# A change to a kernel

A Trainium2 kernel in Tile for eight cores. Each change is traced through the code before it is run; then its result is given, and at the end why.

## The inputs

From the reference program:

~~~python
D_MODEL = 2048
BATCH = 1
SEQ = 512
DEPTH = 1
EXPAND = 2
D_MIX = EXPAND * D_MODEL
W_CONV = D_MIX // 2
W_ATTN = D_MIX - W_CONV
HEAD_DIM = 128
N_HEADS = W_ATTN // HEAD_DIM
CONV_WIDTH = 31
Q_BLOCK = 128
LN_EPS = 1e-5
DN_ALPHA = (2.0 * DEPTH) ** 0.25
DN_BETA = (8.0 * DEPTH) ** -0.25
SPLIT_SIZES = (
    W_CONV,
    W_CONV,
    W_CONV,
    W_ATTN,
    W_ATTN,
    W_ATTN,
    N_HEADS,
    W_ATTN,
)
D_IN = sum(SPLIT_SIZES)
kernel_name = "hybrid_conformer_conv_fox_attn_deepnorm"
_drawn_inputs = setup_float32
def setup_float32(seed: int = 0) -> dict:
    key = jax.random.key(0)
    ks = jax.random.split(key, 12)
    x = jax.random.normal(ks[0], (BATCH, SEQ, D_MODEL), jnp.float32)
    w_in = jax.random.normal(ks[1], (D_MODEL, D_IN), jnp.float32) * D_MODEL ** -0.5
    b_small = 0.02 * jax.random.normal(ks[2], (D_IN,), jnp.float32)
    b_forget = 2.0 + 2.0 * jax.random.uniform(ks[3], (N_HEADS,), jnp.float32)
    f_off = sum(SPLIT_SIZES[:6])
    b_in = b_small.at[f_off:f_off + N_HEADS].set(b_forget)
    w_dw = jax.random.normal(ks[4], (CONV_WIDTH, W_CONV), jnp.float32) * CONV_WIDTH ** -0.5
    b_dw = 0.02 * jax.random.normal(ks[5], (W_CONV,), jnp.float32)
    g_conv_norm = 1.0 + 0.05 * jax.random.normal(ks[6], (W_CONV,), jnp.float32)
    b_conv_norm = 0.02 * jax.random.normal(ks[7], (W_CONV,), jnp.float32)
    w_out = jax.random.normal(ks[8], (D_MIX, D_MODEL), jnp.float32) * (D_MIX ** -0.5) * DN_BETA
    b_out = 0.02 * jax.random.normal(ks[9], (D_MODEL,), jnp.float32)
    g_post = 1.0 + 0.05 * jax.random.normal(ks[10], (D_MODEL,), jnp.float32)
    b_post = 0.02 * jax.random.normal(ks[11], (D_MODEL,), jnp.float32)
    return {"x": x, "w_in": w_in, "b_in": b_in, "w_dw": w_dw, "b_dw": b_dw,
            "g_conv_norm": g_conv_norm, "b_conv_norm": b_conv_norm,
            "w_out": w_out, "b_out": b_out, "g_post": g_post, "b_post": b_post}
def setup_float32(seed=0):
    import zlib
    import numpy as np
    out = dict(_drawn_inputs(seed))
    spreads = {}
    factors = {'b_dw': 8.0, 'g_conv_norm': 7.41, 'b_conv_norm': 28.145, 'b_out': 3.336, 'b_post': 2.912}
    for name, (base, spread) in spreads.items():
        noise = np.random.default_rng([zlib.crc32(name.encode()), seed]).standard_normal(out[name].shape)
        drawn = base * np.exp(spread * noise) if base else spread * noise
        out[name] = __import__('jax').numpy.asarray(drawn.astype(out[name].dtype))
    for name, factor in factors.items():
        out[name] = (out[name] * factor).astype(out[name].dtype)
    return out
def setup_inputs():
    return {k: jnp.asarray(v).astype(jnp.bfloat16) for k, v in setup_float32(0).items()}
~~~

## The kernel

This version passes the check below.

~~~python
import math
import concourse.bass as bass
from concourse.libnrt import PhysicalAddress, get_dma_mask_from_physical, logical_to_physical_core_id
from concourse import mybir
F32 = mybir.dt.float32
BF16 = mybir.dt.bfloat16
ALU = mybir.AluOpType
ACTF = mybir.ActivationFunctionType
AX = mybir.AxisListType
ENG = mybir.EngineType
GROUPS = [list(range(8))]
ALL = ("core_a", "core_b", "hbm")
D = 2048
S = 512
EPS = 1e-5
ALPHA = 2.0 ** 0.25
SCALE = 1.0 / math.sqrt(128.0)
NB = 5
NT = 31 - 4 * NB
def input_shard_spec():
    return {
        "w_dw": (None, ALL),
        "b_dw": (ALL,),
        "g_conv_norm": (ALL,),
        "b_conv_norm": (ALL,),
        "w_out": (None, ALL),
        "b_out": (ALL,),
    }
def kernel(tc, ins, outs):
    nc = tc.nc
    x, w_in, b_in = ins["x"], ins["w_in"], ins["b_in"]
    w_dw, w_out = ins["w_dw"], ins["w_out"]
    out = outs[0]
    x2 = x[0]
    with (
        tc.sbuf_pool(name="big", bufs=1) as big,
        tc.sbuf_pool(name="work", bufs=2) as work,
        tc.tile_pool(name="dram", bufs=1, space=bass.MemoryType.DRAM) as dpool,
        tc.psum_pool(name="ps", bufs=1) as ps,
    ):
        sched = tc.manual_schedule(engines={ENG.PE, ENG.Activation, ENG.DVE, ENG.Pool, ENG.SP})
        sched.__enter__()
        wu = big.tile([128, S], BF16, name="wu")
        nc.vector.memset(wu[:], 0.0)
        xT = big.tile([128, 16, S], BF16, name="xT", tag="B")
        def load_xT(r0, c):
            nc.sync.dma_start_transpose(out=xT[:, c * 4:c * 4 + 4, r0:r0 + 256],
                                        in_=x2[r0:r0 + 256, c * 512:c * 512 + 512])
        load_xT(0, 0)
        pid = nc.sync.partition_id()
        pidp = nc.gpsimd.partition_id()
        pida = nc.scalar.partition_id()
        ident = big.tile([128, 128], BF16, name="ident")
        nc.gpsimd.memset(ident[:], 0.0)
        nc.gpsimd.affine_select(out=ident[:], in_=ident[:], compare_op=ALU.not_equal, fill=1.0, base=0,
                                pattern=[[-1, 128]], channel_multiplier=1)
        negmask = big.tile([128, 128], BF16, name="negmask")
        nc.gpsimd.memset(negmask[:], 0.0)
        nc.gpsimd.affine_select(out=negmask[:], in_=negmask[:], compare_op=ALU.is_ge, fill=-1e30, base=0,
                                pattern=[[-1, 128]], channel_multiplier=1)
        tri = big.tile([128, 128], BF16, name="tri")
        nc.gpsimd.memset(tri[:], 1.0)
        nc.gpsimd.affine_select(out=tri[:], in_=tri[:], compare_op=ALU.is_ge, fill=0.0, base=0,
                                pattern=[[1, 128]], channel_multiplier=-1)
        onesb = big.tile([128, 128], BF16, name="onesb")
        nc.gpsimd.memset(onesb[:], 1.0)
        sel_conv = big.tile([31, 4, NB], BF16, name="sel_conv")
        nc.gpsimd.memset(sel_conv[:], 0.0)
        nc.gpsimd.affine_select(out=sel_conv[:], in_=sel_conv[:], compare_op=ALU.not_equal, fill=1.0, base=-30,
                                pattern=[[1, 4], [4, NB]], channel_multiplier=1)
        OFF = dict(gv=0, gg=2048, gc=4096, q=6144, k=8192, v=10240, ga=12304)
        w3 = w_in[:, :].rearrange("(k p) c -> p k c", p=128)
        W = {}
        def load_w(name, parts=2, eng=nc.sync, pid=pid, which=None):
            wd = 258 if name == "v" else 256
            if name not in W:
                W[name] = big.tile([128, 16, wd], BF16, name="w_" + name, tag="w", bufs=4)
            t = W[name]
            n = 16 // parts
            for j in which or range(parts):
                eng.dma_start(out=t[:, j * n:(j + 1) * n, 0:256],
                              in_=w3[:, j * n:(j + 1) * n, bass.ds(pid * 256 + OFF[name], 256)])
            if name == "v":
                nc.sync.dma_start(out=t[:, :, 256:258], in_=w3[:, :, bass.ds(pid * 2 + 12288, 2)])
        rows = big.tile([128, 256], BF16, name="rows")
        nc.vector.memset(rows[:], 0.0)
        wd_sb = big.tile([31, 256], BF16, name="wd_sb")
        bvf = big.tile([128, 258], BF16, name="bvf")
        bsec = b_in[0:12288].rearrange("(s c) -> s c", c=2048)
        nc.gpsimd.dma_start(out=rows[0:6, :], in_=bsec[:, bass.ds(pidp * 256, 256)])
        nc.gpsimd.dma_start(out=rows[6:7, :], in_=b_in[bass.ds(pidp * 256 + 12304, 256)].unsqueeze(0))
        for i, nm in enumerate(("b_dw", "g_conv_norm", "b_conv_norm")):
            nc.gpsimd.dma_start(out=rows[7 + i:8 + i, :], in_=ins[nm][:].unsqueeze(0))
        nc.gpsimd.dma_start(out=wd_sb[:], in_=w_dw[:, :])
        nc.gpsimd.dma_start(out=rows[10:10 + NT, :], in_=w_dw[0:NT, :])
        load_w("gg", 4, nc.scalar, pida, (0,))
        load_xT(256, 0)
        load_w("gv", 4, which=(0,))
        for c in range(1, 4):
            load_xT(0, c)
            load_w("gg", 4, which=(c,))
            load_xT(256, c)
            load_w("gv", 4, which=(c,))
        load_w("v", 4)
        nc.sync.dma_start(out=bvf[:, 0:256], in_=b_in[bass.ds(pid * 256 + 10240, 256)].partition_broadcast(128))
        nc.sync.dma_start(out=bvf[:, 256:258], in_=b_in[bass.ds(pid * 2 + 12288, 2)].partition_broadcast(128))
        load_w("q")
        wo = big.tile([128, 32, 256], BF16, name="wo")
        wo3 = w_out[:, :].rearrange("(k p) c -> p k c", p=128)
        pvec = big.tile([128, 3, 256], BF16, name="pvec")
        def mm_tile():
            return ps.tile([128, S], F32, name="mm", tag="mm", bufs=4)
        def s_tile():
            return ps.tile([128, S], F32, name="pS", tag="S", bufs=2)
        warm = s_tile()
        for _ in range(8):
            nc.tensor.matmul(warm[:], lhsT=wu[:, 0:128], rhs=wu[:], start=True, stop=True)
        pgg = [mm_tile() for _ in range(2)]
        pgv = [mm_tile() for _ in range(2)]
        def glu_mm(name, p, s0, s1, k0=0, k1=16):
            for kk in range(k0, k1):
                for ct in range(2):
                    nc.tensor.matmul(p[ct][:, s0:s1], lhsT=W[name][:, kk, ct * 128:(ct + 1) * 128],
                                     rhs=xT[:, kk, s0:s1], start=kk == 0 and s0 == 0, stop=kk == 15 and s1 == S)
        for c in range(4):
            glu_mm("gg", pgg, 0, 256, 4 * c, 4 * c + 4)
            glu_mm("gg", pgg, 256, 512, 4 * c, 4 * c + 4)
            if c < 3:
                glu_mm("gv", pgv, 0, 512, 4 * c, 4 * c + 4)
        colv = big.tile([128, 2, 10 + NT], F32, name="colv")
        hcol = big.tile([128, 2, 10 + NT], F32, name="hcol")
        qcol = big.tile([128, 2, 10 + NT], F32, name="qcol")
        def col_vectors():
            pc = ps.tile([128, 2, 128], BF16, name="pc", tag="sm", bufs=1)
            for ct in range(2):
                nc.tensor.transpose(pc[:, ct, :], rows[:, ct * 128:(ct + 1) * 128], ident[:])
            nc.vector.tensor_copy(colv[:], pc[:, :, 0:10 + NT])
            nc.vector.tensor_scalar(hcol[:], colv[:], 0.5, None, ALU.mult)
            nc.vector.tensor_scalar(qcol[:], colv[:], 0.25, None, ALU.mult)
        w4 = big.tile([128, 8 * NB], F32, name="w4")
        mask32 = big.tile([128, 32], F32, name="mask32")
        wst = big.tile([128, 8 * NB, 32], BF16, name="wst")
        def dw_weights():
            w4p = ps.tile([128, 8, NB], F32, name="w4p", tag="sm", bufs=1)
            for j in range(4):
                for g in range(8):
                    nc.tensor.matmul(w4p[32 * j:32 * j + 32, g, :], lhsT=wd_sb[:, 32 * g:32 * g + 32],
                                     rhs=sel_conv[:, j, :], start=True, stop=True, tile_position=(0, 32 * j))
            nc.vector.tensor_scalar(w4[:], w4p[:].rearrange("p a b -> p (a b)"), 0.5, None, ALU.mult)
            nc.vector.tensor_reduce(mask32[:], ident[:].rearrange("p (j c) -> p c j", j=4), AX.X, ALU.add)
        def proj_steps(name, ct, done):
            box = []
            def step(kk):
                if kk == 0:
                    box.append(mm_tile())
                p = box[0]
                nc.tensor.matmul(p[:], lhsT=W[name][:, kk, ct * 128:(ct + 1) * 128], rhs=xT[:, kk, :],
                                 start=kk == 0, stop=kk == 15)
                if kk == 15:
                    done(p)
            return [lambda kk=kk: step(kk) for kk in range(16)]
        def run(steps):
            for f in steps:
                f()
        u = big.tile([128, 2, 544], BF16, name="u")
        nc.gpsimd.memset(u[:, :, 0:32], 0.0)
        tg = []
        def glu_tanh():
            for ct in range(2):
                t = work.tile([128, S], F32, name="tg")
                nc.scalar.activation(t[:], pgg[ct][:], ACTF.Tanh, bias=hcol[:, ct, 1:2], scale=0.5)
                nc.vector.tensor_scalar(t[:], t[:], 1.0, None, ALU.add)
                tg.append(t)
        u_d = dpool.tile([256, 544], BF16, name="u_d")
        u4 = big.tile([128, 8, 540], BF16, name="u4", tag="U")
        col_vectors()
        glu_tanh()
        glu_mm("gv", pgv, 0, 512, 12, 14)
        dw_weights()
        glu_mm("gv", pgv, 0, 512, 14, 16)
        for ct in range(2):
            nc.vector.scalar_tensor_tensor(u[:, ct, 32:544], pgv[ct][:], colv[:, ct, 0:1], tg[ct][:], ALU.add, ALU.mult)
            nc.gpsimd.dma_start(out=u_d[ct * 128:(ct + 1) * 128, :], in_=u[:, ct, :])
        for j in range(4):
            nc.gpsimd.dma_start(out=u4[32 * j:32 * j + 32, :, :],
                                in_=u_d[:, 4 - j:544 - j].rearrange("(g c) s -> c g s", c=32))
        load_w("k", 2, nc.gpsimd, pidp)
        nc.gpsimd.dma_start(out=pvec[:, 0, :], in_=ins["b_out"][:].partition_broadcast(128))
        for i, nm in enumerate(("g_post", "b_post")):
            nc.gpsimd.dma_start(out=pvec[:, 1 + i, :], in_=ins[nm][bass.ds(pidp * 256, 256)].partition_broadcast(128))
        xr = big.tile([128, 3, 256], BF16, name="xr")
        nc.gpsimd.dma_start(out=xr[:], in_=x2[0:384, bass.ds(pidp * 256, 256)].rearrange("(t p) c -> p t c", p=128))
        xr3 = big.tile([64, 2, 256], BF16, name="xr3")
        nc.gpsimd.dma_start(out=xr3[:], in_=x2[384:512, bass.ds(pidp * 256, 256)].rearrange("(t p) c -> p t c", p=64))
        c_sb = big.tile([128, 2, S], F32, name="c_sb", tag="U2")
        taps = [(t, ct) for t in range(NT) for ct in range(2)]
        def conv_taps(n):
            for _ in range(n):
                t, ct = taps.pop(0)
                src, w = u[:, ct, 2 + t:2 + t + S], hcol[:, ct, 10 + t:11 + t]
                if t == 0:
                    nc.vector.tensor_scalar(c_sb[:, ct, :], src, w, colv[:, ct, 7:8], ALU.mult, ALU.add)
                else:
                    nc.vector.scalar_tensor_tensor(c_sb[:, ct, :], src, w, c_sb[:, ct, :], ALU.mult, ALU.add)
        conv_taps(2)
        sst = big.tile([128, 8], F32, name="sst")
        srecv = big.tile([128, 8, 8], F32, name="srecv")
        y = {}
        yg = {}
        yga = big.tile([128, 2, 8, S], BF16, name="yga")
        ygc = big.tile([128, 2, 8, S], BF16, name="ygc")
        for i, nm in enumerate(("a0", "a1", "c0", "c1")):
            y[nm] = big.tile([128, S], BF16, name="y_" + nm)
            yg[nm] = (yga, ygc)[i // 2][:, i % 2]
        nc.gpsimd.tensor_tensor(wst[:], w4[:].unsqueeze(2).to_broadcast([128, 8 * NB, 32]),
                                    mask32[:].unsqueeze(1).to_broadcast([128, 8 * NB, 32]), ALU.mult)
        cctx = tc.collective(replica_groups=GROUPS, shared_outs=[srecv[:], yga[:], ygc[:]], sems=7, stream="y")
        cc = cctx.__enter__()
        vS = big.tile([128, 4, 256], BF16, name="vS")
        fl = big.tile([128, 2, 4], F32, name="fl")
        for st in range(4):
            p = mm_tile()
            for kk in range(16):
                nc.tensor.matmul(p[:, 0:258], lhsT=xT[:, kk, st * 128:(st + 1) * 128], rhs=W["v"][:, kk, :],
                                 start=kk == 0, stop=kk == 15)
            nc.vector.tensor_tensor(vS[:, st, :], p[:, 0:256], bvf[:, 0:256], ALU.add)
            nc.vector.tensor_tensor(fl[:, :, st], p[:, 256:258], bvf[:, 256:258], ALU.add)
            if st < 3:
                conv_taps((2, 2, 3)[st])
        fa = big.tile([128, 8], F32, name="fa")
        fl2 = fl[:].rearrange("p h t -> p (h t)")
        nc.vector.scalar_tensor_tensor(fa[:], fl2, -1.0, fl2, ALU.mult, ALU.max)
        nc.scalar.activation(fa[:], fa[:], ACTF.Exp, scale=-1.0)
        nc.scalar.activation(fa[:], fa[:], ACTF.Ln, bias=1.0)
        conv_taps(2)
        lf = big.tile([128, 8], F32, name="lf")
        nc.vector.scalar_tensor_tensor(lf[:], fl2, 0.0, fa[:], ALU.min, ALU.subtract)
        lsp = big.tile([128, 3, 8], BF16, name="lsp")
        for i in range(3):
            nc.vector.tensor_copy(lsp[:, i, :], lf[:])
            if i < 2:
                nc.vector.tensor_tensor(lf[:], lf[:], lsp[:, i, :], ALU.subtract)
        qT = big.tile([128, 2, S], BF16, name="qT")
        kT = big.tile([128, 2, S], BF16, name="kT")
        qb0 = big.tile([128, 1], F32, name="qb0")
        nc.vector.tensor_scalar(qb0[:], colv[:, 0, 3:4], SCALE, None, ALU.mult)
        def q_done(h):
            if h == 0:
                return lambda p: nc.scalar.activation(qT[:, 0, :], p[:], ACTF.Identity, bias=qb0[:], scale=SCALE)
            return lambda p: nc.vector.tensor_scalar(qT[:, h, :], p[:], colv[:, h, 3:4], SCALE, ALU.add, ALU.mult)
        def k_done(h):
            if h == 0:
                return lambda p: nc.scalar.activation(kT[:, 0, :], p[:], ACTF.Identity, bias=colv[:, 0, 4:5], scale=1.0)
            return lambda p: nc.vector.tensor_scalar(kT[:, h, :], p[:], colv[:, h, 4:5], None, ALU.add)
        run(proj_steps("q", 0, q_done(0)))
        pcum = ps.tile([128, 24], F32, name="pcum", tag="sm", bufs=1)
        nc.tensor.matmul(pcum[:], lhsT=tri[:], rhs=lsp[:].rearrange("p i x -> p (i x)"), start=True, stop=False)
        lsv = lsp[:].rearrange("p i (h t) -> p (i h) t", t=4)
        for t in range(3):
            nc.tensor.matmul(pcum[:].rearrange("p (x t) -> p x t", t=4)[:, :, t + 1:4], lhsT=onesb[:],
                             rhs=lsv[:, :, t:t + 1].to_broadcast([128, 6, 3 - t]), start=False, stop=t == 2)
        cumr = big.tile([128, 8], F32, name="cumr")
        nc.vector.tensor_reduce(cumr[:], pcum[:].rearrange("p (i x) -> p x i", i=3), AX.X, ALU.add)
        cum_d = dpool.tile([8, 128], F32, name="cum_d")
        nc.sync.dma_start(out=cum_d[:, :].rearrange("a b -> b a"), in_=cumr[:])
        cumb = big.tile([128, 2, S], F32, name="cumb", tag="K")
        nc.sync.dma_start(out=cumb[:].rearrange("p h s -> p (h s)"),
                          in_=cum_d[:, :].rearrange("a b -> (a b)").partition_broadcast(128))
        load_w("ga", 8)
        load_w("gc", 8)
        conv_taps(len(taps))
        run(proj_steps("k", 0, k_done(0)))
        cumd = big.tile([128, 2, S], F32, name="cumd", tag="CD")
        for h in range(2):
            nc.gpsimd.tensor_tensor(cumd[:, h, :].rearrange("p (t k) -> p t k", t=4),
                                    cumb[:, h, :].rearrange("p (t k) -> p t k", t=4),
                                    negmask[:].unsqueeze(1).to_broadcast([128, 4, 128]), ALU.subtract)
        cbq = big.tile([128, 4, S], BF16, name="cbq", tag="C")
        cq = cbq[:, 2:4]
        for ct in range(2):
            p = mm_tile()
            for b in range(NB):
                for g4 in range(4):
                    g = ct * 4 + g4
                    nc.tensor.matmul(p[32 * g4:32 * g4 + 32, :], lhsT=wst[:, g * NB + b, :],
                                     rhs=u4[:, g, 28 - 4 * b:28 - 4 * b + S], start=b == 0, stop=b == NB - 1,
                                     tile_position=(0, 32 * g4))
            nc.vector.tensor_tensor(c_sb[:, ct, :], p[:], c_sb[:, ct, :], ALU.add)
            nc.scalar.activation(cq[:, ct, :], c_sb[:, ct, :], ACTF.Square)
        nc.vector.tensor_tensor(cbq[:, 0, :], c_sb[:, 0, :], c_sb[:, 1, :], ALU.add)
        nc.vector.tensor_tensor(cbq[:, 1, :], cq[:, 0, :], cq[:, 1, :], ALU.add)
        tres = big.tile([128, 3, 256], F32, name="tres")
        tres3 = big.tile([64, 2, 256], F32, name="tres3")
        G = {}
        held = {}
        def gate_done(name, ct):
            def f(p):
                held[name, ct] = p
            return f
        def gate_a(ct):
            t = work.tile([128, S], F32, name="tg")
            nc.scalar.activation(t[:], held["ga", ct][:], ACTF.Tanh, bias=hcol[:, ct, 6:7], scale=0.5)
            if ct == 0:
                zb = work.tile([128, S], F32, name="vb")
                nc.scalar.activation(zb[:], held["ga", ct][:], ACTF.Identity, bias=colv[:, ct, 6:7], scale=1.0)
                G["z"] = zb
            G[ct] = t
        def gate_b():
            g = big.tile([128, S], F32, name="g_ga0", tag="m3")
            nc.vector.scalar_tensor_tensor(g[:], G[0][:], 1.0, G["z"][:], ALU.add, ALU.mult)
            G[0] = g
        SEND = dict(a0=1, c0=2, a1=3, c1=4)
        def send_y(nm, lo=0, hi=S):
            sem = cc.sems[SEND[nm] + (2 if lo else 0)]
            inc = cc.remote_dma_broadcast_einops(yg[nm][:, :, lo:hi], y[nm][:, lo:hi], remote_sem=sem,
                                                 repeat="R p s -> S p R s")
            cc.wait_inc(sem, inc, acquire=[yg[nm][:, :, lo:hi]])
        fill = proj_steps("q", 1, q_done(1)) + proj_steps("k", 1, k_done(1))
        for ct in range(2):
            for nm in ("ga", "gc"):
                fill += proj_steps(nm, ct, gate_done(nm, ct))
        def fl_(n):
            for _ in range(n):
                if fill:
                    fill.pop(0)()
        def conv_stats():
            p = ps.tile([128, 8], F32, name="pst", tag="sm", bufs=1)
            for i in range(2):
                for st in range(4):
                    nc.tensor.matmul(p[:, i * 4 + st:i * 4 + st + 1], lhsT=cbq[:, i, st * 128:(st + 1) * 128],
                                     rhs=onesb[:, 0:1], start=True, stop=True)
            nc.vector.tensor_copy(sst[:], p[:])
        cn = {}
        mr = big.tile([128, 2, 4], F32, name="mr")
        mr_d = dpool.tile([8, 128], F32, name="mr_d")
        mb = big.tile([128, 2, S], F32, name="mb", tag="m0")
        def conv_moments():
            tot, lo, e2 = (big.tile([128, w], F32, name=nm) for nm, w in (("ctot", 8), ("clo", 4), ("ce2", 4)))
            nc.vector.tensor_reduce(tot[:], srecv[:].rearrange("p r j -> p j r"), AX.X, ALU.add)
            nc.vector.tensor_scalar(mr[:, 0, :], tot[:, 0:4], 1.0 / D, None, ALU.mult)
            nc.vector.tensor_scalar(e2[:], tot[:, 4:8], 1.0 / D, None, ALU.mult)
            nc.vector.tensor_tensor(lo[:], mr[:, 0, :], mr[:, 0, :], ALU.mult)
            nc.vector.tensor_tensor(e2[:], e2[:], lo[:], ALU.subtract)
            nc.vector.tensor_scalar(e2[:], e2[:], 0.0, EPS, ALU.max, ALU.add)
            nc.scalar.activation(e2[:], e2[:], ACTF.Sqrt)
            nc.vector.reciprocal(mr[:, 1, :], e2[:])
            nc.sync.dma_start(out=mr_d[:, :].rearrange("a b -> b a"), in_=mr[:].rearrange("p a b -> p (a b)"))
            nc.sync.dma_start(out=mb[:].rearrange("p a s -> p (a s)"),
                              in_=mr_d[:, :].rearrange("a b -> (a b)").partition_broadcast(128))
            for j in (3, 2, 1, 0):
                nc.sync.dma_start(out=wo[:, j * 8:(j + 1) * 8, :], in_=wo3[:, j * 8:(j + 1) * 8, :])
        def conv_norm_a():
            for ct in range(2):
                d = c_sb[:, ct, :]
                nc.gpsimd.tensor_tensor(d, d, mb[:, 0, :], ALU.subtract)
                nc.gpsimd.tensor_tensor(d, d, mb[:, 1, :], ALU.mult)
        def conv_norm_b(ct):
            d = c_sb[:, ct, :]
            t = work.tile([128, S], F32, name="tg")
            nc.scalar.activation(t[:], d, ACTF.Tanh, bias=hcol[:, ct, 9:10], scale=hcol[:, ct, 8:9])
            nc.gpsimd.tensor_scalar(d, d, qcol[:, ct, 8:9], qcol[:, ct, 9:10], ALU.mult, ALU.add)
            cn[ct] = t
        def conv_norm_c(ct):
            t2 = big.tile([128, S], F32, name=f"cn{ct}")
            nc.vector.scalar_tensor_tensor(t2[:], cn[ct][:], 1.0, c_sb[:, ct, :], ALU.add, ALU.mult)
            cn[ct] = t2
        def y_conv(ct):
            p = held["gc", ct]
            t = work.tile([128, S], F32, name="tg")
            nc.scalar.activation(t[:], p[:], ACTF.Tanh, bias=hcol[:, ct, 2:3], scale=0.5)
            w = work.tile([128, S], F32, name="vb")
            nc.vector.scalar_tensor_tensor(w[:], p[:], colv[:, ct, 2:3], cn[ct][:], ALU.add, ALU.mult)
            for lo, hi in ((0, 256), (256, 512)) if ct else ((0, 512),):
                nc.vector.scalar_tensor_tensor(y[f"c{ct}"][:, lo:hi], t[:, lo:hi], 1.0, w[:, lo:hi], ALU.add, ALU.mult)
                send_y(f"c{ct}", lo, hi)
        st_ = {}
        def att_s(h, qb):
            nk = (qb + 1) * 128
            p = ps.tile([128, S], F32, name="pS", tag="S", bufs=2)
            k0 = nk - 128
            nc.tensor.matmul(p[:, 0:nk], lhsT=qT[:, h, k0:nk], rhs=kT[:, h, 0:nk], start=True, stop=True)
            lg = work.tile([128, S], F32, name="lg")
            if qb:
                nc.vector.tensor_tensor(lg[:, 0:k0], p[:, 0:k0], cumb[:, h, 0:k0], ALU.subtract)
            nc.vector.tensor_tensor(lg[:, k0:nk], p[:, k0:nk], cumd[:, h, k0:nk], ALU.subtract)
            mx = work.tile([128, 1], F32, name="mx")
            nc.vector.tensor_reduce(mx[:], lg[:, 0:nk], AX.X, ALU.max, negate=True)
            st_[h, qb] = (lg, mx)
        def att_e(h, qb):
            nk = (qb + 1) * 128
            lg, mx = st_[h, qb]
            pe = work.tile([128, S], BF16, name="pe", bufs=3)
            rs = work.tile([128, 1], F32, name="rs", bufs=3)
            nc.scalar.activation(pe[:, 0:nk], lg[:, 0:nk], ACTF.Exp, bias=mx[:], scale=1.0, accum_out=rs[:])
            st_[h, qb] = (pe, rs)
        def att_n(h, qb):
            nk = (qb + 1) * 128
            pe, rs = st_[h, qb]
            nc.vector.reciprocal(rs[:], rs[:])
            nc.vector.tensor_scalar(pe[:, 0:nk], pe[:, 0:nk], rs[:], 0.5, ALU.mult, ALU.mult)
        def att_pt(h, qb):
            pe, _ = st_[h, qb]
            pt = ps.tile([128, 8, 128], BF16, name="pt", tag="tr", bufs=1)
            for kb in range(qb + 1):
                nc.tensor.transpose(pt[:, kb, :], pe[:, kb * 128:(kb + 1) * 128], ident[:])
            pts = work.tile([128, 4, 128], BF16, name="pts")
            nc.scalar.copy(pts[:, 0:qb + 1, :], pt[:, 0:qb + 1, :])
            st_[h, qb] = pts
        po = {}
        def att_pv(h, qb):
            nk = (qb + 1) * 128
            if qb == 0:
                po[h] = mm_tile()
            pts = st_[h, qb]
            for kb in range(qb + 1):
                nc.tensor.matmul(po[h][:, qb * 128:nk], lhsT=vS[:, kb, h * 128:(h + 1) * 128], rhs=pts[:, kb, :],
                                 start=kb == 0, stop=kb == qb)
        def y_attn0():
            nc.vector.tensor_tensor(y["a0"][:], po[0][:], G[0][:], ALU.mult)
            send_y("a0")
        def y_attn1(lo, hi):
            if lo == 0:
                G["w"] = work.tile([128, S], F32, name="vb")
            w = G["w"]
            nc.vector.tensor_copy(w[:, lo:hi], po[1][:, lo:hi])
            nc.vector.scalar_tensor_tensor(w[:, lo:hi], held["ga", 1][:, lo:hi], colv[:, 1, 6:7], w[:, lo:hi], ALU.add,
                                           ALU.mult)
            nc.vector.scalar_tensor_tensor(y["a1"][:, lo:hi], G[1][:, lo:hi], 1.0, w[:, lo:hi], ALU.add, ALU.mult)
            send_y("a1", lo, hi)
        fl_(12)
        conv_stats()
        inc = cc.remote_dma_broadcast_einops(srecv[:], sst[:], remote_sem=cc.sems[0], repeat="R p j -> S p R j")
        cc.wait_inc(cc.sems[0], inc, acquire=[srecv[:]])
        nc.gpsimd.tensor_scalar(tres[:], xr[:], ALPHA, None, ALU.mult)
        nc.gpsimd.tensor_tensor(tres[:], tres[:], pvec[:, 0, :].unsqueeze(1).to_broadcast([128, 3, 256]), ALU.add)
        nc.gpsimd.tensor_scalar(tres3[:], xr3[:], ALPHA, None, ALU.mult)
        nc.gpsimd.tensor_tensor(tres3[:], tres3[:], pvec[0:64, 0, :].unsqueeze(1).to_broadcast([64, 2, 256]), ALU.add)
        SEQ = [(h, qb) for h in range(2) for qb in range(4)]
        fl_(4)
        att_s(0, 0)
        conv_moments()
        att_e(0, 0)
        fl_(4)
        att_s(0, 1)
        att_n(0, 0)
        att_e(0, 1)
        fl_(4)
        extra = {
            4: (lambda: conv_norm_b(0),),
            5: (lambda: conv_norm_c(0), lambda: conv_norm_b(1), lambda: gate_a(0)),
            6: (gate_b, y_attn0),
            7: (lambda: y_conv(0),),
            8: (lambda: conv_norm_c(1),),
            9: (lambda: gate_a(1),),
        }
        for i in range(2, 10):
            n = 7 if i < 3 else 5 if i < 4 else 4
            if i < 8:
                att_s(*SEQ[i])
            if i - 1 < 8:
                att_n(*SEQ[i - 1])
            fl_(n)
            att_pt(*SEQ[i - 2])
            if i == 2:
                conv_norm_a()
            if i < 8:
                att_e(*SEQ[i])
            fl_(n)
            for f in extra.get(i, ()):
                f()
            att_pv(*SEQ[i - 2])
        y_attn1(0, 256)
        y_attn1(256, 512)
        fl_(200)
        y_conv(1)
        cctx.__exit__(None, None, None)
        dummy = work.tile([1, 1], F32, name="dummy")
        nc.scalar.activation(dummy[:], y["c1"][0:1, 0:1], ACTF.Square)
        nc.scalar.activation(dummy[:], dummy[:], ACTF.Sqrt)
        KBASE = dict(a0=16, a1=17, c0=0, c1=1)
        op = {}
        def out_part(st, nm, lo=0, hi=8):
            if st not in op:
                op[st] = s_tile() if st < 2 else mm_tile()
            for R in range(lo, hi):
                nc.tensor.matmul(op[st][:, 0:256], lhsT=yg[nm][:, R, st * 128:(st + 1) * 128],
                                 rhs=wo[:, KBASE[nm] + 2 * R, :], start=nm == "a0" and R == 0,
                                 stop=nm == "c1" and R == 7)
        def out_part3(a, nm):
            if (3, a) not in op:
                op[3, a] = mm_tile()
            r0 = 384 + 64 * a
            for R in range(8):
                for h in range(2):
                    nc.tensor.matmul(op[3, a][64 * h:64 * h + 64, 0:128], lhsT=yg[nm][:, R, r0:r0 + 64],
                                     rhs=wo[:, KBASE[nm] + 2 * R, h * 128:h * 128 + 128],
                                     start=nm == "a0" and R == 0, stop=nm == "c1" and R == 7,
                                     tile_position=(0, 64 * h))
        finB = big.tile([128, 3, 8, 256], BF16, name="finB", tag="B")
        finC = big.tile([64, 2, 8, 256], BF16, name="finC")
        strecv = {st: big.tile([128, 8, 2] if st < 3 else [64, 8, 4], F32, name=f"strecv{st}")[:] for st in range(5)}
        stats = big.tile([128, 3, 2], F32, name="stats")
        stat3 = [big.tile([64, 4], F32, name=f"stat3{a}") for a in range(2)]
        res = {st: big.tile([128, 256], F32, name=f"res{st}")[:] for st in range(3)}
        res.update({3 + a: big.tile([64, 256], F32, name=f"res{3 + a}")[:] for a in range(2)})
        fin = {st: finB[:, st] for st in range(3)}
        fin.update({3 + a: finC[:, a] for a in range(2)})
        rows_of = {0: (0, 128), 1: (128, 256), 2: (256, 384), 3: (384, 448), 4: (448, 512)}
        tctx = tc.collective(replica_groups=GROUPS, shared_outs=[*strecv.values(), finB[:], finC[:]], sems=11, stream="t")
        ct_ = tctx.__enter__()
        def tail_a(st, mid=None):
            sq = work.tile([128, 256], F32, name="sq")
            if st < 3:
                nc.vector.scalar_tensor_tensor(res[st], op[st][:, 0:256], 1.0, tres[:, st, :], ALU.mult, ALU.add,
                                               accum_out=stats[:, st, 0:1])
                nc.scalar.activation(sq[:], res[st], ACTF.Square, scale=math.sqrt(D), accum_out=stats[:, st, 1:2])
                return
            a = st - 3
            for h in range(2):
                r = res[st][:, h * 128:h * 128 + 128]
                nc.vector.scalar_tensor_tensor(r, op[3, a][64 * h:64 * h + 64, 0:128], 1.0,
                                               tres3[:, a, h * 128:h * 128 + 128], ALU.mult, ALU.add,
                                               accum_out=stat3[a][:, h:1 + h])
                if h == 0:
                    nc.scalar.activation(sq[0:64, 0:128], r, ACTF.Square, scale=math.sqrt(D),
                                         accum_out=stat3[a][:, 2 + h:3 + h])
                else:
                    if mid:
                        mid()
                    nc.vector.scalar_tensor_tensor(sq[0:64, 128:256], r, float(D), r, ALU.mult, ALU.mult,
                                                   accum_out=stat3[a][:, 2 + h:3 + h])
        def tail_b(st):
            inc = ct_.remote_dma_broadcast_einops(strecv[st], stats[:, st, :] if st < 3 else stat3[st - 3][:],
                                                  remote_sem=ct_.sems[st], repeat="R p j -> S p R j")
            ct_.wait_inc(ct_.sems[st], inc, acquire=[strecv[st]])
        def norm(st):
            n = 128 if st < 3 else 64
            tot, rstd, mu, ex2 = (big.tile([128, w], F32, name=f"{nm}{st}")[0:n]
                                  for nm, w in (("tot", 2), ("rstd", 1), ("mu", 1), ("ex2", 1)))
            if st < 3:
                nc.vector.tensor_reduce(tot, strecv[st].rearrange("p r j -> p j r"), AX.X, ALU.add)
            else:
                nc.vector.tensor_reduce(tot, strecv[st].rearrange("p r (j h) -> p j r h", h=2), AX.XY, ALU.add)
            yield
            nc.vector.tensor_scalar(mu, tot[:, 0:1], 1.0 / D, None, ALU.mult)
            nc.vector.tensor_scalar(ex2, tot[:, 1:2], 1.0 / (D * D), EPS, ALU.mult, ALU.add)
            yield
            nc.vector.scalar_tensor_tensor(rstd, tot[:, 0:1], tot[:, 0:1], tot[:, 1:2], ALU.mult, ALU.min)
            nc.scalar.activation(rstd, rstd, ACTF.Sqrt, bias=ex2, scale=-1.0 / (D * D))
            yield
            nc.vector.scalar_tensor_tensor(res[st], res[st], mu, pvec[0:n, 1, :], ALU.subtract, ALU.mult)
            yield
            nc.vector.reciprocal(rstd, rstd)
            yield
            for c in (slice(0, 248), slice(248, 256)) if st == 1 else (slice(0, 256),):
                nc.vector.scalar_tensor_tensor(fin[st][:, 0, c], res[st][:, c], rstd, pvec[0:n, 2, c], ALU.mult, ALU.add)
                yield
        sent = []
        def tail_d(st):
            sem, src = ct_.sems[5 + st], fin[st][:, 0, :]
            lo, hi = rows_of[st]
            sent.append(src)
            for arm in tc.SwitchCoreId([ENG.Pool, ENG.SP], n=128):
                rank = arm.logical % 8
                phys0 = logical_to_physical_core_id(arm.logical - rank, arm.node_id_4, trn_type="TRN2")
                pa = PhysicalAddress.from_phys(phys0)
                if rank == 0:
                    total = 0
                    for r2 in range(1, 8):
                        ph = logical_to_physical_core_id(arm.logical + r2, arm.node_id_4, trn_type="TRN2")
                        total += bin(get_dma_mask_from_physical(ph, phys0)).count("1")
                    ct_.wait_inc(sem, total, acquire=[fin[st][:, 1:8, :]])
                    nc.sync.dma_start(out=out[0, lo:hi, :], in_=fin[st].rearrange("p r c -> p (r c)"))
                else:
                    mask = get_dma_mask_from_physical(arm.pa.phys, phys0)
                    ct_.remote_dma(fin[st][:, rank, :], src, remote_sem=sem, pid=pa.pnc, routing_id=pa.rid,
                                   dma_engine_mask=mask, local_sem=ct_.sems[10])
                    if st == 4:
                        ct_.wait_inc(ct_.sems[10], bin(mask).count("1") * len(sent), acquire_for_writing=sent,
                                     block_collective=True)
        def step(g, n=1):
            for _ in range(n):
                next(g)
        ORD = ("a0", "c0", "a1", "c1")
        for nm in ORD[:3]:
            for st in (0, 1):
                out_part(st, nm)
        out_part(2, "a0", 0, 2)
        for st in (0, 1):
            out_part(st, "c1")
            tail_a(st)
            tail_b(st)
        out_part(2, "a0", 2, 8)
        for nm in ORD[1:]:
            out_part(2, nm)
        n0, n1, n2, n3, n4 = (norm(st) for st in range(5))
        step(n0, 5)
        step(n1, 3)
        step(n0)
        tail_d(0)
        step(n1, 3)
        tail_a(2)
        tail_b(2)
        for nm in ORD:
            out_part3(0, nm)
        step(n2, 3)
        tail_a(3, lambda: step(n1))
        tail_d(1)
        tail_b(3)
        step(n2, 3)
        tail_d(2)
        for nm in ORD:
            out_part3(1, nm)
        step(n3, 2)
        tail_a(4, lambda: step(n3))
        tail_b(4)
        step(n3, 3)
        tail_d(3)
        step(n4, 6)
        tail_d(4)
        tctx.__exit__(None, None, None)
        sched.__exit__(None, None, None)
~~~

## The check

Each version is built for the chip and then run in the instruction-level simulator with its race detector on. The run must end, and the outputs must be finite and agree with the reference within bounds. A version can fail by a data race, a semaphore race, a deadlock, NaN or inf, wrong values, a read of memory that it has not written, or a refusal by the build. The simulator fills memory that was never written with NaN and refuses most reads of bytes that still belong to an earlier tile. Tile gives a tile its slot at its first write; tiles of one tag take their slots in the order in which the code first writes them, while other ready work may be reordered; a deadlock over slots is found when the kernel is built.

## Change 1, to the kernel above

~~~diff
--- before.py
+++ after.py
@@ -316,9 +316,8 @@
                                                  repeat="R p s -> S p R s")
             cc.wait_inc(sem, inc, acquire=[yg[nm][:, :, lo:hi]])
         fill = proj_steps("q", 1, q_done(1)) + proj_steps("k", 1, k_done(1))
-        for ct in range(2):
-            for nm in ("ga", "gc"):
-                fill += proj_steps(nm, ct, gate_done(nm, ct))
+        for nm, ct in (("ga", 0), ("gc", 0), ("gc", 1), ("ga", 1)):
+            fill += proj_steps(nm, ct, gate_done(nm, ct))
         def fl_(n):
             for _ in range(n):
                 if fill:
@@ -370,9 +369,8 @@
             nc.scalar.activation(t[:], p[:], ACTF.Tanh, bias=hcol[:, ct, 2:3], scale=0.5)
             w = work.tile([128, S], F32, name="vb")
             nc.vector.scalar_tensor_tensor(w[:], p[:], colv[:, ct, 2:3], cn[ct][:], ALU.add, ALU.mult)
-            for lo, hi in ((0, 256), (256, 512)) if ct else ((0, 512),):
-                nc.vector.scalar_tensor_tensor(y[f"c{ct}"][:, lo:hi], t[:, lo:hi], 1.0, w[:, lo:hi], ALU.add, ALU.mult)
-                send_y(f"c{ct}", lo, hi)
+            nc.vector.scalar_tensor_tensor(y[f"c{ct}"][:], t[:], 1.0, w[:], ALU.add, ALU.mult)
+            send_y(f"c{ct}")
         st_ = {}
         def att_s(h, qb):
             nk = (qb + 1) * 128
@@ -448,9 +446,9 @@
         extra = {
             4: (lambda: conv_norm_b(0),),
             5: (lambda: conv_norm_c(0), lambda: conv_norm_b(1), lambda: gate_a(0)),
-            6: (gate_b, y_attn0),
-            7: (lambda: y_conv(0),),
-            8: (lambda: conv_norm_c(1),),
+            6: (gate_b, lambda: y_conv(0), y_attn0),
+            7: (lambda: conv_norm_c(1),),
+            8: (lambda: y_conv(1),),
             9: (lambda: gate_a(1),),
         }
         for i in range(2, 10):
@@ -459,24 +457,23 @@
                 att_s(*SEQ[i])
             if i - 1 < 8:
                 att_n(*SEQ[i - 1])
-            fl_(n)
+            fl_(n + 3 if i == 2 else n)
             att_pt(*SEQ[i - 2])
             if i == 2:
                 conv_norm_a()
             if i < 8:
                 att_e(*SEQ[i])
-            fl_(n)
+            fl_(n - 3 if i == 2 else n)
             for f in extra.get(i, ()):
                 f()
             att_pv(*SEQ[i - 2])
         y_attn1(0, 256)
         y_attn1(256, 512)
-        fl_(200)
-        y_conv(1)
         cctx.__exit__(None, None, None)
         dummy = work.tile([1, 1], F32, name="dummy")
-        nc.scalar.activation(dummy[:], y["c1"][0:1, 0:1], ACTF.Square)
+        nc.scalar.activation(dummy[:], y["a1"][0:1, 511:512], ACTF.Square)
         nc.scalar.activation(dummy[:], dummy[:], ACTF.Sqrt)
+        ORD = ("c0", "a0", "c1", "a1")
         KBASE = dict(a0=16, a1=17, c0=0, c1=1)
         op = {}
         def out_part(st, nm, lo=0, hi=8):
@@ -484,8 +481,8 @@
                 op[st] = s_tile() if st < 2 else mm_tile()
             for R in range(lo, hi):
                 nc.tensor.matmul(op[st][:, 0:256], lhsT=yg[nm][:, R, st * 128:(st + 1) * 128],
-                                 rhs=wo[:, KBASE[nm] + 2 * R, :], start=nm == "a0" and R == 0,
-                                 stop=nm == "c1" and R == 7)
+                                 rhs=wo[:, KBASE[nm] + 2 * R, :], start=nm == ORD[0] and R == 0,
+                                 stop=nm == ORD[3] and R == 7)
         def out_part3(a, nm):
             if (3, a) not in op:
                 op[3, a] = mm_tile()
@@ -494,7 +491,7 @@
                 for h in range(2):
                     nc.tensor.matmul(op[3, a][64 * h:64 * h + 64, 0:128], lhsT=yg[nm][:, R, r0:r0 + 64],
                                      rhs=wo[:, KBASE[nm] + 2 * R, h * 128:h * 128 + 128],
-                                     start=nm == "a0" and R == 0, stop=nm == "c1" and R == 7,
+                                     start=nm == ORD[0] and R == 0, stop=nm == ORD[3] and R == 7,
                                      tile_position=(0, 64 * h))
         finB = big.tile([128, 3, 8, 256], BF16, name="finB", tag="B")
         finC = big.tile([64, 2, 8, 256], BF16, name="finC")
@@ -581,16 +578,15 @@
         def step(g, n=1):
             for _ in range(n):
                 next(g)
-        ORD = ("a0", "c0", "a1", "c1")
         for nm in ORD[:3]:
             for st in (0, 1):
                 out_part(st, nm)
-        out_part(2, "a0", 0, 2)
+        out_part(2, ORD[0], 0, 2)
         for st in (0, 1):
-            out_part(st, "c1")
+            out_part(st, ORD[3])
             tail_a(st)
             tail_b(st)
-        out_part(2, "a0", 2, 8)
+        out_part(2, ORD[0], 2, 8)
         for nm in ORD[1:]:
             out_part(2, nm)
         n0, n1, n2, n3, n4 = (norm(st) for st in range(5))
~~~

### Trace

1. Hunks in order.
 - `fill`: order becomes q1, k1, ga0, gc0, gc1, ga1 (PSUM tag `mm`, bufs=4).
 - `y_conv`: c1 is written and sent whole on `cc.sems[4]`; `cc.sems[6]` drops out.
 - `extra`: y_conv(0) moves to i=6 ahead of `y_attn0`; conv_norm_c(1) to 7; y_conv(1) to 8.
 - i=2 split becomes 10+4 instead of 7+7; `fl_(200)` and the trailing `y_conv(1)` go.
 - `dummy` reads `y["a1"][0:1, 511:512]`.
 - `ORD` moves up and becomes c0, a0, c1, a1; start and stop follow `ORD[0]` and `ORD[3]`, as do the output calls.

2. Is every fill step still issued once `fl_(200)` is gone? The list holds 6×16 = 96 closures. Before the loop: 12+4+4+4 = 24. i=2 gives 10+4, reaching 38. i=3 gives 5+5, reaching 48. i=4 to 9 give 8 each: 56, 64, 72, 80, 88, 96. The list empties in the second `fl_(n)` of i=9, so nothing remains for the removed line.

3. Does each consumer find its `held` entry? Indices: ga0 32–47, gc0 48–63, gc1 64–79, ga1 80–95.
 - gate_a(0) at i=5: ga0 ended at i=3.
 - y_conv(0) at i=6: gc0 ended at count 64, in i=5.
 - y_conv(1) at i=8: gc1 ended at count 80, in i=7.
 - gate_a(1) at i=9: ga1 ends at count 96 in the second `fl_(n)`, which precedes `for f in extra.get(i, ())`. This is the tightest one, and the order of the lines supplies it.
 - y_attn1 comes after the loop, when `held["ga", 1]` exists and `att_pv(1,3)` at i=9 has filled `po[1]`.

4. Do the four `mm` slots deadlock? First writes from the conv pair on: conv0, conv1, q1, k1, ga0 (i=2, now in the first fill), po0 (end of i=2), gc0 (i=4), gc1 (i=6, step 64), po1 (end of i=6), ga1 (i=8, step 80), op2, op3a0, op3a1. Call the slots A to D for conv0, conv1, q1, k1.
 - ga0 takes A and po0 takes B, after the DVE adds into `c_sb`, which are issued before the loop.
 - gc0 takes C after q_done(1); gc1 takes D after k_done(1), issued at step 31 in i=2.
 - po1 needs A: ga0's readers are both activations of gate_a(0) at i=5.
 - In strict rotation ga1 needs B: po0's last reader is `y_attn0` at i=6.
 - In strict rotation op2 takes C (gc0, read by y_conv(0) at i=6), op3a0 takes D (gc1, i=8), op3a1 takes A (po1, read in y_attn1).
 Each release stands earlier in the code than the writer needing it, and none of those readers needs a PE instruction behind the waiting one. Even strict rotation has no cycle.

5. Could the `tg` tag (bufs=2) lock? Writers in the loop: cnb0 (i=4), cnb1 (i=5), gate_a0 (i=5), y_conv0 (i=6), y_conv1 (i=8), gate_a1 (i=9). At i=5, conv_norm_c(0) is issued first and frees cnb0, so cnb1 and gate_a0 hold the two slots. y_conv0 at i=6 needs one: cnb1 lives until conv_norm_c(1) at i=7, but `gate_b` stands first in the tuple and frees gate_a0. With slots taken from a free pool that suffices; the prior order also wrote y_conv0's `t` before conv_norm_c(1), so this requirement is not new. At i=8 both slots are free again: y_conv1 takes one and gate_a1 another, the latter live until the second y_attn1.

6. `vb` (bufs=2): zb (i=5) is freed by gate_b at i=6; y_conv0's `w` is used up at i=6, y_conv1's at i=8, then `G["w"]` starts after the loop. At most two are live, with releases preceding demands.

7. Is `cn[ct]` ready? cn[0] becomes the `cn0` tile at i=5, before i=6. cn[1] gets its tanh at i=5, is combined at i=7 and read at i=8. `cn0` and `cn1` are separate names, so no sharing arises.

8. Engine queues at i=6. DVE: gate_b, y_conv(0)'s two operations, y_attn0. ACT: the tanh on gc0, waiting only on PE steps through 63 and gate_b's release. y_attn0 reads `po[0]`, completed by att_pv(0,3) at the end of i=5. ACT and DVE both read gc0's bank in y_conv; a pair in one bank would collide according to the Trainium skill's PSUM page, but both go through one Tile tile, so the accesses are serialized.

9. i=2 shift: step 31's k_done(1), on DVE, now precedes att_pt(0,0). It waits on PE steps already queued ahead of that transpose. kT[:,1] is first read at i=4. The ACT copy in att_pt and att_e do not feed those steps. No loop.

10. Semaphores. stats 0; c0 → 2; a0 → 1; c1 → 4 with lo=0; a1 halves → 3 and 5. Each is used by one broadcast and one `wait_inc`, with the increment returned by that call. Would the idle sems[6] cause trouble? Nothing increments it or waits on it in the printed lines; the collective class itself is not printed, so a check on unused semaphores is not assumed. Send order is the same on all cores. No Pool compute stands between the i=6 sends and the tail: conv_norm_b(1)'s Pool operation is at i=5, so even a blocking wait there starves no sender's inputs of Pool work.

11. c1 coverage: `y["c1"][:]` is 512 columns and the acquire covers `yg["c1"][:, :, 0:512]`, so out_part and out_part3 reads lie inside it. a1 is acquired in 0:256 and 256:512, as needed.

12. Accumulation in the output. c0, R=0 comes first for op[0], op[1], op[2] and op3, and a1, R=7 last. op[2] starts with R 0–2, then 2–8 with start false, then ORD[1:]; other banks' starts do not touch it. In op3 each half h starts in its own quadrants (tile_position 0 and 64). `tail_a(st)` follows out_part(st, "a1"), the stop. KBASE is by name, so the `wo` rows still match. Summation order alone changes, in fp32.

13. `dummy`: y["a1"][0:1,511:512] is [1,1] bf16 at byte 1022, element-aligned, written by the second y_attn1 before it. `ORD` is bound before any out_part call. No tile is added, so space does not grow.

14. Forecast: no fault follows from the printed lines. The riskiest access is gate_a(1) reading ga1, closed by the 96th step being issued in i=9's second `fl_(n)`; next is y_conv0's `tg` slot, closed by `gate_b` standing first. The idle semaphore is the remaining doubt. A pass is expected.

Verdict before the run: it passes the check (chance of passing: 88 in 100).

### Result

The version passed the check.

## Why change 1 passed

A near version deadlocked:

~~~text
concourse.bass_interp.DeadlockException: Deadlock detected!
Tile tg_858 (needed by I-859, InstActivation from kernel.py::369) is waiting for a slot of tag 'tg' (without tag= or offset=, a tile's tag is its name) of pool 'work' (bufs=2); all of that tag's slots are held by tg_822, tg_825.
If the tiles on a line above must be live at the same time, raise bufs= for their tag or give some of them another tag.
Core 0, ins I-861, InstTensorScalarPtr from kernel.py::371 deadlocked waiting for instruction I-859, InstActivation from kernel.py::369 to complete in instruction I-861
[cut]
~~~

From that version to this one:

~~~diff
--- before.py
+++ after.py
@@ -447,5 +447,5 @@
             4: (lambda: conv_norm_b(0),),
             5: (lambda: conv_norm_c(0), lambda: conv_norm_b(1), lambda: gate_a(0)),
-            6: (lambda: y_conv(0), gate_b, y_attn0),
+            6: (gate_b, lambda: y_conv(0), y_attn0),
             7: (lambda: conv_norm_c(1),),
             8: (lambda: y_conv(1),),
~~~

The tightest place is tag `tg` of pool `work` (bufs=2) at i=6. By then `conv_norm_b(1)` and `gate_a(0)` at i=5 hold both slots. The tanh in `conv_norm_b(1)` is last read by `conv_norm_c(1)`, which stands at i=7. The tanh in `gate_a(0)` is last read by `gate_b`. `y_conv(0)` needs a third `t`, so one of those readers must come before it on DVE. The printed `6: (gate_b, lambda: y_conv(0), y_attn0)` puts `gate_b` first: it frees a slot, and the Tanh in `y_conv` can start.

The near version had `(lambda: y_conv(0), gate_b, y_attn0)`. Its message says tile `tg_858`, needed by an InstActivation, waits for a slot while `tg_822` and `tg_825` hold all of them, and that I-861, InstTensorScalarPtr, waits for I-859. By the line numbers of change 1's diff, line 369 is the Tanh in `y_conv` and line 371 is the `scalar_tensor_tensor` that writes `w`. I-861 does not read `t`; it reads the same PSUM tile `p` as the Tanh, and Tile serializes two engines' accesses to one bank, so it waits for the Tanh. `gate_b` stands behind I-861 in DVE's manual order and cannot run. By the code, the holders are the tiles of `conv_norm_b(1)` and `gate_a(0)`, since `conv_norm_c(0)` has already released the one of `conv_norm_b(0)`.

The rule, from message and code: a slot's releasing reader must not stand, in an engine's fixed order, behind an instruction that waits for that slot. Other tags also release before demand: `mm` gets C for gc0 and D for gc1 before op2 and op3.

On a chip. No chip run of this version is shown, and a pass in the simulator leaves that open.

The trace in hindsight. Step 5 decided it: it names both holders of `tg` and the line order that frees one. Step 12's "R 0–2, then 2–8" is loose, not wrong about the order: these are the bounds of the calls, so `out_part(2, ORD[0], 0, 2)` runs R = 0 and 1 and the later call runs R = 2 to 7. The counts of steps 2 and 3 hold. The pass settles the idle `cc.sems[6]` doubt of step 10 for the checker; that step rested on the unprinted collective class.

To carry over. When a reorder moves a consumer that takes a slot of a two-slot tag, list the live holders and check that one holder's last reader stands earlier on the engine that would otherwise wait.
